# A change to a kernel

A Trainium2 kernel in raw Bass. Each change is traced through the code before it is run; then its result is given, and at the end why.

## The inputs

From the reference program:

~~~python
D_MODEL = 1024
BATCH = 1
SEQ = 512
DEPTH = 2
DEC_BATCH = 8
DEC_SEQ = 4
PAST_LEN = 512
PAGE_SIZE = 128
N_A_LAYERS = DEPTH // 2
N_B_LAYERS = DEPTH - N_A_LAYERS
D_FF = -(-8 * D_MODEL // (3 * 256)) * 256
CHUNK = 128
D_A = 2 * D_MODEL
A_GROUPS = 8
HEAD_DIM = 64
N_HEADS = D_MODEL // HEAD_DIM
N_KV_HEADS = 4
Q_PER_KV = N_HEADS // N_KV_HEADS
ROPE_DIM = HEAD_DIM // 4
ROPE_THETA = 500000.0
CMP_STRIDE = 16
CMP_LEN = 2 * CMP_STRIDE
SEL_BLOCK = 64
SEL_TOPK = 16
WINDOW = 512
Q_BLOCK = 128
N_BRANCH = 3
EPS = 1e-6
ATTN_SCALE = HEAD_DIM ** -0.5
kernel_name = 'yoco_gmlp_nsa_decode_step'
~~~

The reference program's inputs, by name, type and shape:

~~~text
x_prompt: float32 [1, 512, 1024]
x_sample: float32 [8, 4, 1024]
cache_kv_cmp: float32 [40, 128, 2, 4, 64]
cache_kv_slc: float32 [40, 128, 2, 4, 64]
state_kv_win: float32 [8, 512, 2, 4, 64]
page_table: int32 [8, 4]
norm_mix: float32 [2, 1024]
norm_ffn: float32 [2, 1024]
ffn_w_gate: float32 [2, 1024, 2816]
ffn_w_up: float32 [2, 1024, 2816]
ffn_w_down: float32 [2, 2816, 1024]
a_w_in: float32 [1, 1024, 4096]
a_ln_g: float32 [1, 2048]
a_ln_b: float32 [1, 2048]
a_w_spatial: float32 [1, 8, 128, 128]
a_b_spatial: float32 [1, 8, 128]
a_w_out: float32 [1, 2048, 1024]
kv_norm: float32 [1024]
kv_w: float32 [1024, 1536]
k_norm_cmp: float32 [64]
k_norm_slc: float32 [64]
k_norm_win: float32 [64]
cmp_pos_k: float32 [32, 64]
cmp_pos_v: float32 [32, 64]
cmp_w_k: float32 [32, 64, 64]
cmp_w_v: float32 [32, 64, 64]
b_w_in: float32 [1, 1024, 1072]
b_q_norm: float32 [1, 64]
b_w_out: float32 [1, 1024, 1024]
~~~

## The kernel

This version passes the check below. Parts that the changes do not touch are left out, as marked.

~~~python
import numpy as np
from contextlib import ExitStack
import concourse.bass as bass
from concourse import mybir
F32 = mybir.dt.float32
F32R = mybir.dt.float32r
I32 = mybir.dt.int32
ALU = mybir.AluOpType
ACT = mybir.ActivationFunctionType
AX = mybir.AxisListType
P = 128
D = 1024
KT = D // P
TP, NB, TS = 512, 8, 4
TD = NB * TS
T = TP + TD
HALF = T // 2
TT = TP // P + 1
PAD = TT * P - T
FF = 2816
DA = 2048
GA = 8
NH, NG, R, HD = 16, 4, 4, 64
NBR = 3
PAST, PAGE = 512, 128
PAGES = PAST // PAGE
NPOOL = 40
SUB, NCMP = 16, 31
NSEQ = 1 + NB
EPS = 1e-6
SCALE = HD ** -0.5
NEG = -1e30
FLOOR = -1e29
CW = 256
QT = TP // P
TILE_B = T * 4
ACTB = KT * TILE_B + PAD * 4
A_BASE = 1152
A_RAW = A_BASE
A_WH = A_RAW + 2 * KT * CW * 4
A_WL = A_WH + 2 * KT * CW * 4
A_HT = A_WL + 2 * KT * CW * 4
A_P0 = A_HT + KT * TILE_B
A_P1 = A_P0 + 2 * ACTB
A_P2 = A_P1 + 2 * ACTB
A_V = A_P2 + 2 * KT * TILE_B
A_SG = A_V + TT * DA * 4
A_C = A_SG + 2 * TILE_B
C_ID, C_ONE, C_KEPT = 0, 128, 256
C_TRIL, C_BD, C_REP, C_EARLY = 0, 128, 160, 192
C_BONE, C_CAUS, C_CMP = 0, 128, 256
# ... lines 52 to 54 left out
C_SEL = C_ROPE + TT * 16
C_HM = C_SEL + (NB // 2) * P
C_LATE = C_HM + NH
# ... lines 58 to 60 left out
    late = np.zeros((P, C_LATE), np.float32)
# ... lines 62 to 72 left out
    for qt in range(QT):
# ... lines 74 to 77 left out
    row = np.arange(P)
# ... lines 79 to 94 left out
        self.eng, self.sem, self.n, self.turn = eng, sem, 0, 0
    def put(self, ins):
        ins.then_inc(self.sem, 1)
        self.n += 1
    def settle(self):
        self.eng.wait_ge(self.sem, self.turn + self.n)
# ... lines 101 to 104 left out
        self.turn, self.at = i * per, self.n + per
# ... lines 106 to 112 left out
        self.unit = 0
        self.use = 0
        self.up = 0
    def take(self, items, units, up=0):
        at = (self.item, self.unit, self.use, self.up)
# ... lines 118 to 122 left out
def build_program(nc, x_prompt, x_sample, cache_kv_cmp, cache_kv_slc, state_kv_win, page_table,
# ... lines 124 to 131 left out
    def at(name, addr, shape, dt=F32):
        return nc.alloc_sbuf_tensor_at(name, shape, dt, offset=addr)
    def sem(name):
        return ctx.enter_context(nc.semaphore(name))
# ... lines 136 to 148 left out
    small = at("small", A_C + 1504, [P, 2, 16])
# ... lines 150 to 152 left out
    C_MS, C_RS, C_NIL = 48, 56, 64
    A_X = A_C + 1824
# ... lines 155 to 157 left out
    late = at("late", A_X, [P, C_LATE])
    hgain = at("hgain", A_X + C_LATE * 4, [P, 3, HD])
    gates = at("gates", A_X + C_LATE * 4 + 768, [P, TT, 3 * NH])
# ... lines 161 to 168 left out
    kvtok = at("kvtok", A_P2, [P, TT, NBR * 512])
    qTn = at("qTn", A_P2 + 30720, [P, KT, T])
    qTr = at("qTr", A_P2 + 30720 + KT * TILE_B, [P, KT, T])
    KTb = at("KTb", A_P2 + 30720 + 2 * KT * TILE_B, [P, 2, 2, PAST])
    knT = at("knT", A_P2 + 38912 + 2 * KT * TILE_B, [P, 2, 2, TD])
    assert A_P2 + 38912 + 2 * KT * TILE_B + 512 <= A_SG
    qtok = at("qtok", A_P0, [P, TT, D])
    gw = at("gw", A_P0 + 20480, [P, KT, 3 * NH])
    ksqt = at("ksqt", A_P0 + 22528, [P, TT, 512])
    qsqt = [at(f"qsqt{j}", A_V + 13312 + 5120 * j, [P, TT, CW]) for j in range(2)]
    gwh = at("gwh", A_V + 24576, [P, KT, 3 * NH], F32R)
    gwl = at("gwl", A_V + 26112, [P, KT, 3 * NH], F32R)
    gT = at("gT", A_V + 27648, [3 * NH, T])
    rt = at("rt", A_P0 + 32768, [P, 4, TT * NG * 8])
    assert 32768 + 16 * TT * NG * 8 <= 2 * ACTB
    W2 = at("W2", A_WH, [P, 2, SUB, HD])
    posr = at("posr", A_SG, [SUB, 2, P])
    posT = at("posT", A_SG + 1024, [P, 2, SUB])
    cbuf = [at(f"cbuf{j}", A_WH + 8192 + 8192 * j, [P, PAGES, 512]) for j in range(2)]
    T2 = at("T2", A_P1, [P, 2, NG, PAST])
    vc = at("vc", A_P0 + 20480, [NCMP, NSEQ, 256])
# ... lines 190 to 206 stand in the diff
    KTd = [KTb, at("KTd1", A_P2, [P, 2, 2, PAST])]
    gtmp = at("gtmp", A_SG + 2048, [P, NB // 2, NH, 3])
    PS = ctx.enter_context(nc.psum_tensor("PS", [P, 8, 512], F32))
    ident = cst[:, C_ID:C_ID + P]
    ones = cst[:, C_ONE:C_ONE + P]
# ... lines 212 to 229 left out
    s_out = sem("outputs_stored")
    tok_done = sem("token_major_stored")
    gate_mm, gate_done = sem("gate_products"), sem("gates_done")
    gw_hi, gw_lo, gate_st, gate_tr = sem("gate_weights_high"), sem("gate_weights_split"), sem("gates_stored"), sem("gates_turned")
    k_sq, k_ms, k_sd, k_done = sem("head_squares"), sem("head_means"), sem("head_deviations"), sem("heads_ready")
    t_done, t_evd, t_eva = sem("qk_transposed"), sem("qk_stored_dve"), sem("qk_stored_act")
    c_load = [sem("cmp_cache0"), sem("cmp_cache1")]
    c_tr, c_lo, c_up, c_mm, c_st = sem("cmp_transposed"), sem("cmp_lower"), sem("cmp_upper"), sem("cmp_products"), sem("cmp_stored")
# ... lines 238 to 244 stand in the diff
    kv_load = [sem(f"sample_cache{j}") for j in range(6)]
    d_tr, d_kd, d_ka = sem("sample_keys_transposed"), sem("sample_keys_dve"), sem("sample_keys_act")
    d_s, d_mx, d_ex, d_p = sem("sample_scores"), sem("sample_maxima"), sem("sample_exp"), sem("sample_probs")
    d_pt, d_ptd, d_pta, d_o, d_oe, d_ot, d_oh = (
        sem("sample_probsT"), sem("sample_probsT_dve"), sem("sample_probsT_act"), sem("sample_out"),
# ... lines 250 to 263 left out
    at_ffn = [take_ffn()]
    at_kv = plan.take(6, 6)
    at_q = plan.take(4, 4)
    at_wo = plan.take(4, 4)
# ... lines 268 to 276 stand in the diff
    def pair_of(c):
        return (act1, act2)[c % 2]
    def psum_u(ps, mt):
        return PS[:, 4 * ps + 2 * mt:4 * ps + 2 * mt + 2, 0:HALF]
    def cols(x, c, n=1):
        return x[:, bass.ds(c, n), :] if not isinstance(c, int) else x[:, c:c + n, :]
    block = ctx.enter_context(nc.Block())
    @block.sync
    def _(sp):
# ... lines 286 to 294 left out
        def segment(at, w, turns, c0=0, r0=0, kn=KT, w_b=None):
            item = at[0]
            with sp.Fori(0, turns) as i:
                for s in range(2):
                    if w_b is None:
                        c = sp.snap(c0 + (2 * i + s) * CW)
                        src = block_of(w, r0, kn, c)
                    else:
                        c = sp.snap(c0 + i * CW)
                        src = block_of((w, w_b)[s], r0, kn, c)
# ... lines 305 to 315 left out
        sp.dma_start(xtok[0:TD, QT, :], x_sample.rearrange("b t d -> (b t) d")).then_inc(s_x[QT], 16)
        segment(at_v, a_w_in[0], 4, c0=DA)
        for j, g in enumerate((a_ln_g, a_ln_b)):
            sp.dma_start(ln_gb[:, j, :], g.to_broadcast([P, DA])).then_inc(s_ln, 16)
# ... lines 320 to 328 left out
        sp.dma_start(a_v_sample[0].rearrange("b t d -> (b t) d"), vt[0:TD, QT, :]).then_inc(s_out, 16)
# ... lines 330 to 332 left out
        sp.dma_start(late[:, :], c_late).then_inc(s_late, 16)
        for j, g in enumerate((b_q_norm[0], k_norm_slc, k_norm_win)):
            sp.dma_start(hgain[:, j, :], g.rearrange("(o d) -> o d", o=1).to_broadcast([P, HD])).then_inc(s_late, 16)
        for g2 in range(2):
            sp.dma_start(knc[64 * g2:64 * g2 + 64, :], k_norm_cmp.rearrange("(d o) -> d o", o=1)).then_inc(s_late, 16)
# ... lines 338 to 341 left out
        sp.dma_start(gw[:, :, :], b_w_in[0][:, D:D + 3 * NH].rearrange("(k p) n -> p k n", p=P)).then_inc(s_gw, 16)
# ... lines 343 to 346 left out
        for dst, dst_s, br in ((kv_cmp_prompt, kv_cmp_sample, 0), (kv_slc_prompt, kv_slc_sample, 1),
                               (kv_win_prompt, None, 2)):
            sp.dma_start(dst[0].rearrange("(t p) a g d -> p t (a g d)", p=P),
                         kvtok[:, 0:QT, 512 * br:512 * br + 512]).then_inc(s_out, 16)
            if dst_s is not None:
                sp.dma_start(dst_s.rearrange("b t a g d -> (b t) (a g d)"),
                             kvtok[0:TD, QT, 512 * br:512 * br + 512]).then_inc(s_out, 16)
        for b in range(NB):
            sp.dma_start(kv_win_sample[b, PAST - TS:PAST].rearrange("t a g d -> t (a g d)"),
                         kvtok[TS * b:TS * b + TS, QT, 1024:1536]).then_inc(s_out, 16)
        sp.wait_ge(halves, 2 * (at_q[1] + 4))
        for j, w in enumerate((cmp_w_k, cmp_w_v)):
# ... lines 359 to 361 left out
        def pages(dst, src, b, sem_):
            for pg in range(PAGES):
                v = sp.value_load(ptab[0:1, b * PAGES + pg:b * PAGES + pg + 1], min_val=0, max_val=NPOOL - 1)
                row = src.rearrange("n s a g d -> (n s) (a g d)")[bass.ds(v * PAGE, PAGE), :]
                sp.dma_start(dst[:, pg, :], row).then_inc(sem_, 16)
        sp.wait_ge(s_ptab, 16)
        for b in range(NB):
            if b >= 2:
                sp.wait_ge(c_tr, 4 * b)
            pages(cbuf[b % 2], cache_kv_cmp, b, c_load[b % 2])
        def sample(b):
            j = b % len(slots)
# ... lines 374 to 384 stand in the diff
        sp.wait_ge(d_o, 1)
        for b in range(6, NB):
            sample(b)
        sp.wait_ge(d_o, 2)
        with sp.Fori(0, 2) as i:
            for s in range(2):
# ... lines 391 to 393 left out
                v = b_w_out[0][:, bass.ds(c, CW)].rearrange("(p g r d) n -> p g d r n", p=2, g=2, r=R)
                for g2 in range(2):
                    for p in range(2):
                        sp.dma_start(raw[64 * g2:64 * g2 + 64, s, R * p:R * p + R, :], v[p, g2]).then_inc(loaded[s], 16)
        ffn(1)
        for t in range(TT):
            m = P if t < QT else TD
            sp.wait_ge(y_evd, t + 1)
            sp.wait_ge(y_eva, t + 1)
            dst = y_prompt[0, t * P:(t + 1) * P, :] if t < QT else y_sample.rearrange("b t d -> (b t) d")
            sp.dma_start(dst, ytok[t % 2][0:m, :]).then_inc(y_st[t % 2], 16)
        sp.wait_ge(y_st[0], 48)
        sp.wait_ge(y_st[1], 32)
        sp.wait_ge(s_out, OUTS)
    @block.tensor
    def _(pe):
        def item_a(rs, ps, n, use, X, kn=KT, fresh=None):
            xh, xl = X
            def products(mt, k):
                for W, Xp, last in ((wh, xh, False), (wh, xl, False), (wl, xh, True)):
                    for h in range(2):
                        mm = pe.matmul(PS[:, 4 * ps + 2 * mt + h, 0:HALF], W[:, rs, k, mt * P:mt * P + P],
                                       Xp[:, k * T + h * HALF:k * T + h * HALF + HALF],
                                       start=(k == 0 and W is wh and Xp is xh), stop=(k == kn - 1 and last))
                if k == kn - 1:
                    mm.then_inc(halves, 1)
# ... lines 420 to 431 left out
        def item_b(rs, ps, n, use, X, kn=KT, fresh=None):
            xh, xl = X
            def products(t, k):
                a = k * T + t * P
                for Xp, W in ((xh, wh), (xh, wl), (xl, wh)):
                    mm = pe.matmul(PS[:, 4 * ps + t // 2, t % 2 * CW:t % 2 * CW + CW], Xp[:, a:a + P], W[:, rs, k, :],
# ... lines 438 to 440 left out
            if fresh is None:
                for t in range(TT):
                    if t in (0, QT):
                        pe.wait_ge(free[ps], 2 * use + (t == QT) + 1)
                    for k in range(KT):
                        mm = products(t, k)
                    if t in (QT - 1, QT):
                        mm.then_inc(halves, 1)
            else:
# ... lines 450 to 454 left out
                for t in range(1, TT, 2):
                    for k in range(KT):
                        mm = products(t, k)
                mm.then_inc(halves, 2)
        def segment(item, at, turns, X, kn=KT, fresh=None):
# ... lines 460 to 569 left out
        for br in range(2):
# ... lines 571 to 577 left out
        bank = t_bank(n)
        for br in range(2):
# ... lines 580 to 586 left out
        for t in range(TT):
            m = P if t < QT else TD
            tr = pe.transpose(PS[0:m, 0, t * 48:t * 48 + 48], gT[:, t * P:t * P + m], ident[0:3 * NH, 0:3 * NH])
        tr.then_inc(gate_tr, 1)
        def turn_queries(t, p, bank):
            m = P if t < QT else TD
            for r in range(R):
                tr = pe.transpose(PS[:, bank, r * P:r * P + m], qtok[0:m, t, (R * p + r) * P:(R * p + r + 1) * P],
# ... lines 595 to 598 left out
        for bp in range(NB // 2):
            mm = pe.matmul(PS[:, 5, 48 * bp:48 * bp + 48], late[0:TD, C_SEL + bp * P:C_SEL + (bp + 1) * P],
# ... lines 601 to 603 left out
        for j in range(2):
            tr = pe.transpose(PS[:, 0, j * SUB:j * SUB + SUB], posr[:, j, :], ident[0:SUB, 0:SUB])
# ... lines 606 to 610 left out
        for j in range(2):
            for g2 in range(2):
                for l in range(SUB):
                    mm = pe.matmul(PS[64 * g2:64 * g2 + 64, 0, j:j + 1], W2[:, j, l, :], posT[:, j, l:l + 1],
# ... lines 615 to 623 left out
        def cmp_finish(q):
            pe.wait_ge(n_sq, q + 1)
            if q >= 1:
                pe.wait_ge(n_ms, q)
                pe.wait_ge(vc_done, q)
# ... lines 629 to 631 left out
            for p in range(2):
                tr = pe.transpose(PS[0:NCMP, 7, P + p * P:2 * P + p * P], vcr[:, q, p, :], ident)
            tr.then_inc(vc_tr, 1)
        def cmp_turn(x):
# ... lines 636 to 638 left out
            for p in range(2):
# ... lines 640 to 643 left out
                for pg in range(PAGES):
                    c0 = 256 * j + P * p
                    rows = kvtok[:, pg, c0:c0 + P] if q == 0 else cbuf[(q - 1) % 2][:, pg, c0:c0 + P]
                    tr = pe.transpose(PS[:, m % 4, pg * P:pg * P + P], rows, ident)
                tr.then_inc(c_tr, 1)
        def cmp_mix(x):
# ... lines 650 to 654 left out
            for l in range(SUB):
                for g2 in range(2):
                    rows = T2[:, j, g2:NG:2, l:l + SUB * (NCMP - 1) + 1:SUB]
                    mm = pe.matmul(PS[64 * g2:64 * g2 + 64, 4 + x % 2, 0:2 * NCMP], W2[:, j, l, :], rows,
                                   start=(l == 0), stop=(l == SUB - 1))
            mm.then_inc(c_mm, 1)
        pe.wait_ge(c_fin, 1)
        cmp_turn(0)
        for x in range(2 * NSEQ):
            if x + 1 < 2 * NSEQ:
                cmp_turn(x + 1)
            if x == 1:
                pe.wait_ge(g_d, 1)
            if x >= 2 and x % 2 == 0:
                cmp_finish(x // 2 - 1)
            if 4 <= x < 4 + TQ:
# ... lines 671 to 726 stand in the diff
            C = slots[b % len(slots)]
            pe.wait_ge(kv_load[b % len(slots)], 16 * (PAGES + 1) * (b // len(slots) + 1))
            for br in range(2):
                for p in range(2):
                    if b >= 1:
                        pe.wait_ge((d_kd, d_ka)[p], 2 * (b - 1) + br + 1)
                    for pg in range(PAGES):
                        tr = pe.transpose(PS[:, 2 * br + p, pg * P:pg * P + P], C[:, br, pg, P * p:P * p + P], ident)
                    tr.then_inc(d_tr, 1)
        def d_scores(b):
            bp, s = b // 2, b % 2
            rows = slice(64 * s, 64 * s + 64)
            if bp >= 1 and s == 0:
                pe.wait_ge(d_ex, 5 * bp)
            for br in range(2):
                pe.wait_ge(d_kd, 2 * b + br + 1)
                pe.wait_ge(d_ka, 2 * b + br + 1)
                for p in range(2):
                    pe.matmul(PS[rows, 4 + br, :], Qbd[:, 1, p, b, :], KTd[s][:, br, p, :], start=(p == 0), stop=(p == 1))
# ... lines 746 to 748 left out
            for p in range(2):
                mm = pe.matmul(PS[rows, 6, 2 * TD:2 * TD + NCMP], Qbd[:, 0, p, b, :], kcr[:, 1 + b, p, :],
                               start=(p == 0), stop=(p == 1))
            mm.then_inc(d_s, 1)
        def d_turn(bp):
            pe.wait_ge(d_p, 3 * bp + 3)
            for br in range(2):
                for pg in range(PAGES):
                    c0 = br * (PAST + TD) + pg * P
                    pe.transpose(PS[:, br, pg * P:pg * P + P], PD[:, c0:c0 + P], ident)
            for br in range(2):
                c0 = br * (PAST + TD) + PAST
                pe.transpose(PS[0:TD, 2, br * P:br * P + P], PD[:, c0:c0 + TD], ident)
            c0 = 2 * (PAST + TD)
            pe.transpose(PS[0:NCMP, 2, 2 * P:3 * P], PD[:, c0:c0 + NCMP], ident).then_inc(d_pt, 1)
        def d_weigh(bp):
# ... lines 765 to 768 left out
            for s in range(2):
                C = slots[(2 * bp + s) % len(slots)]
                rows = slice(64 * s, 64 * s + 64)
                out = PS[rows, 7, 0:256]
                for br in range(2):
# ... lines 774 to 776 left out
                    c0 = 512 * (1 + br) + 256
                    pe.matmul(out, PTn[:, br, rows], kvtok[0:TD, QT, c0:c0 + 256], start=False, stop=False)
                mm = pe.matmul(out, PTn[0:NCMP, 2, rows], vc[:, 1 + 2 * bp + s, :], start=False, stop=True)
            mm.then_inc(d_o, 1)
        def d_back(bp):
            pe.wait_ge(d_oe, bp + 1)
            for p in range(2):
                tr = pe.transpose(PS[:, 7, 256 + P * p:256 + P * p + P], od[:, P * p:P * p + P], ident)
# ... lines 785 to 791 stand in the diff
        d_keys(3)
        for bp in range(NB // 2):
            if bp + 1 < NB // 2:
                d_scores(2 * bp + 2)
# ... lines 796 to 798 left out
            if 2 * bp + 4 < NB:
                d_keys(2 * bp + 4)
            d_back(bp)
            if 2 * bp + 4 < NB:
# ... lines 803 to 808 left out
        for t in range(TT):
            m = P if t < QT else TD
            for half in range(2):
                bank = 2 * (t % 4) + half
                if t >= 4:
                    pe.wait_ge((y_evd, y_eva)[half], t - 3)
                for j in range(4):
                    tr = pe.transpose(PS[0:m, bank, j * P:j * P + P], hT[:, 4 * half + j, t * P:t * P + m], ident)
                tr.then_inc(y_tr, 1)
    def turned(n):
        bank = 1 + n % 4 if n < TK + TQ else 6
# ... lines 820 to 845 left out
    def _(act):
        def split(rs, n, turn, unit=None):
# ... lines 848 to 851 left out
        def segment(at, turns, evac, tail=True):
            item, unit, use, up = at
# ... lines 854 to 928 left out
        def normalise(c):
            for t in range(TT):
                v = vt[:, t, 512 * c:512 * c + 512]
                act.activation(v, v, ACT.Identity, bias=stats[:, 40 + t:41 + t],
                               scale=stats[:, 32 + t:33 + t]).then_inc(v_norm, 1)
        normalise(0)
        for c in range(2):
            item, unit, use, up = at_mix[c]
# ... lines 937 to 965 left out
        for br in range(2):
            c0 = 512 * (1 + br)
# ... lines 968 to 972 left out
        for q in range(NG):
# ... lines 974 to 980 left out
            act.activation(qsqt[s][:, :, :].rearrange("p t (r d) -> p t r d", d=HD), query(q), ACT.Square).then_inc(k_sq, 1)
# ... lines 982 to 984 left out
        for h in range(2):
            act.wait_ge(gate_mm, h + 1)
            act.activation(gT[:, h * HALF:h * HALF + HALF], PS[0:3 * NH, 5 * h, 0:HALF], ACT.Copy).then_inc(gate_st, 1)
        def take(n):
            act.wait_ge(t_done, n + 1)
            dst, src = turned(n)
            act.activation(dst, src, ACT.Copy).then_inc(t_eva, 1)
# ... lines 992 to 999 left out
        def lower(x):
            for m in (2 * x, 2 * x + 1):
                act.wait_ge(c_tr, m + 1)
                two = T2[:, x % 2, 2 * (m % 2), :]
                act.activation(two[0:64, :], PS[0:64, m % 4, :], ACT.Copy).then_inc(c_lo, 1)
                act.activation(two[64:P, 0:PAST - SUB], PS[0:64, m % 4, SUB:PAST], ACT.Copy).then_inc(c_lo, 1)
        def cmp_finish(q):
            act.wait_ge(n_ms, q + 1)
            act.activation(krs[:, q, :, :], krs[:, q, :, :], ACT.Sqrt).then_inc(c_sq, 1)
            act.wait_ge(vc_tr, q + 1)
            act.activation(vc[:, q, :], PS[0:NCMP, 7, P:3 * P], ACT.Copy).then_inc(vc_done, 1)
        lower(0)
        for x in range(2 * NSEQ):
            if x + 1 < 2 * NSEQ:
                lower(x + 1)
            if x >= 2 and x % 2 == 0:
                cmp_finish(x // 2 - 1)
# ... lines 1017 to 1052 stand in the diff
            for br in range(2):
                act.wait_ge(d_tr, 4 * b + 2 * br + 2)
                act.activation(KTd[b % 2][:, br, 1, :], PS[:, 2 * br + 1, :], ACT.Copy).then_inc(d_ka, 1)
        def d_exps(bp):
            act.wait_ge(d_mx, bp + 1)
            W = PAST + TD
            for j, (c0, n, src, row) in enumerate(((0, PAST, PS[:, 4, :], 1), (W, PAST, PS[:, 5, :], 2),
                                                   (PAST, TD, PS[:, 6, 0:TD], 1), (W + PAST, TD, PS[:, 6, TD:2 * TD], 2),
                                                   (2 * W, NCMP, PS[:, 6, 2 * TD:2 * TD + NCMP], 0))):
                act.activation(PD[:, c0:c0 + n], src, ACT.Exp, bias=small[:, 0, 3 + row:4 + row], scale=SCALE,
                               accum_out=small[:, 0, 6 + j:7 + j]).then_inc(d_ex, 1)
# ... lines 1064 to 1068 left out
        for bp in range(NB // 2):
            act.wait_ge(d_pt, bp + 1)
            act.activation(PTd[:, 4:8, :].rearrange("p k t -> p (k t)"), PS[:, 1, :], ACT.Copy).then_inc(d_pta, 1)
# ... lines 1072 to 1074 left out
            act.activation(od[:, :], PS[:, 7, 0:256], ACT.Copy).then_inc(d_oe, 1)
# ... lines 1076 to 1078 left out
            for p in range(2):
                for g2 in range(2):
                    act.activation(head_out(oT, p, g2, bp), head_psum(p, g2), ACT.Copy).then_inc(d_oh, 1)
            if 2 * bp + 4 < NB:
                d_keys(2 * bp + 5)
        act.wait_ge(d_oh, 4 * (NB // 2))
        split(0, at_wo[0], at_wo[0] // 2)
        for k in range(KT):
            act.activation(act0[0][:, k * T:(k + 1) * T], oT[:, k, :], ACT.Copy).then_inc(o_hi, 1)
# ... lines 1088 to 1099 left out
    def _(dve):
        link = Link(dve, dstep)
# ... lines 1102 to 1105 left out
        def segment(at, turns, evac, tail=True, steps=0):
            item, unit, use, up = at
# ... lines 1108 to 1294 left out
        for br in range(2):
# ... lines 1296 to 1299 left out
        for br in range(2):
            heads(key(br), 20 * br, 1 + br)
        for br in range(2):
# ... lines 1303 to 1348 left out
        def cmp_mean(q):
            dve.wait_ge(n_sum, q + 1)
            dve.wait_ge(vc_tr, q + 1)
            dve.tensor_scalar(krs[:, q, :, :].rearrange("p a n -> p (a n)"), PS[:, 7, 0:2 * NCMP], 1.0 / HD, EPS,
                              ALU.mult, ALU.add).then_inc(n_ms, 1)
        def cmp_norm(q):
# ... lines 1355 to 1357 left out
            dve.scalar_tensor_tensor(out=k, in0=k, scalar=knc[:, :], in1=r, op0=ALU.mult, op1=ALU.mult).then_inc(n_done, 1)
        def sample_queries(kind):
            q = (qTn, qTr)[kind]
            for p in range(2):
                for g2 in range(2):
                    g = 2 * p + g2
                    dst = Qbd[64 * g2:64 * g2 + 64, kind, p, :, 16 * g:16 * g + 16].rearrange("q b (r t) -> q b r t", r=R)
                    src = q[64 * g2:64 * g2 + 64, R * p:R * p + R, TP:T].rearrange("q r (b t) -> q b r t", b=NB)
                    dve.tensor_copy(dst, src).then_inc(q_bd, 1)
        upper(0)
        for x in range(2 * NSEQ):
# ... lines 1369 to 1373 left out
            if 1 <= x <= 2 * TT and x % 2 == 1:
                dve.wait_ge(t_done, TK + 2 * t + 2)
                rope_products(rows(t), NH, t, 0)
            elif 1 <= x <= 2 * TT:
                link.settle()
                rope_sums(rows(t), NH, t, 0)
                link.settle()
                dve.memset(small[:, 1, 2:3], 0.0).then_inc(k_done, 1)
            dve.wait_ge(c_mm, x + 1)
            q = x // 2
            dst = (kcr, vcr)[x % 2][:, q, :, :].rearrange("p a n -> p (a n)")
            dve.tensor_scalar(dst, PS[:, 4 + x % 2, 0:2 * NCMP], cbias[:, x % 2:x % 2 + 1], None, ALU.add).then_inc(c_st, 1)
            if x % 2 == 0:
                dve.wait_ge(c_st, x + 1)
                dve.tensor_tensor(ksq[:, q, :, :], kcr[:, q, :, :], kcr[:, q, :, :], ALU.mult).then_inc(n_sq, 1)
                if x >= 2:
                    cmp_norm(q - 1)
            if x == 4 + TQ:
                link(dve.memset(Qbd[:, :, :, :, :], 0.0))
                sample_queries(0)
            if x == 5 + TQ:
                dve.wait_ge(t_evd, (TK + TQ + 1) // 2)
                dve.wait_ge(t_eva, (TK + TQ) // 2 + TQ)
# ... lines 1397 to 1439 stand in the diff
                dve.wait_ge(s_out, OUTS)
            for br in range(2):
                dve.wait_ge(d_tr, 4 * b + 2 * br + 1)
                dve.tensor_copy(KTd[b % 2][:, br, 0, :], PS[:, 2 * br, :]).then_inc(d_kd, 1)
        def d_maxima(bp):
            dve.wait_ge(d_s, 2 * bp + 2)
            w = PS[:, 5, 0:TS]
            link.put(dve.tensor_tensor(w, w, late[:, C_WIN:C_WIN + TS], ALU.add))
            v = PS[:, 6, 0:2 * TD].rearrange("p (b t) -> p b t", b=2)
            link(dve.tensor_tensor(v, v, late[:, C_NEW + bp * TD:C_NEW + (bp + 1) * TD].unsqueeze(1).to_broadcast([P, 2, TD]), ALU.add))
            link.put(dve.tensor_reduce(small[:, 1, 2:4], v, AX.X, ALU.max))
            link.put(dve.tensor_reduce(small[:, 0, 0:1], PS[:, 6, 2 * TD:2 * TD + NCMP], AX.X, ALU.max))
            link(dve.tensor_reduce(small[:, 1, 0:2], PS[:, 4:6, :], AX.X, ALU.max))
            link(dve.tensor_tensor(small[:, 0, 1:3], small[:, 1, 0:2], small[:, 1, 2:4], ALU.max))
            dve.tensor_scalar(small[:, 0, 3:6], small[:, 0, 0:3], FLOOR, -SCALE, ALU.max, ALU.mult).then_inc(d_mx, 1)
        def d_scale(bp):
            dve.wait_ge(d_ex, 5 * bp + 5)
            f = small[:, 1, 4:7]
# ... lines 1458 to 1462 left out
            for j, (c0, n) in enumerate(((2 * W, NCMP), (0, W), (W, W))):
                v = PD[:, c0:c0 + n]
                dve.tensor_scalar(v, v, small[:, 1, 4 + j:5 + j], None, ALU.mult).then_inc(d_p, 1)
# ... lines 1466 to 1470 left out
        for bp in range(NB // 2):
# ... lines 1472 to 1475 left out
            dve.tensor_copy(PTn[0:NCMP, 2, :], PS[0:NCMP, 2, 2 * P:3 * P]).then_inc(d_ptd, 1)
            if bp + 1 < NB // 2:
                d_maxima(bp + 1)
            if 2 * bp + 4 < NB:
# ... lines 1480 to 1482 left out
        for k in range(KT):
            dve.wait_ge(o_hi, k + 1)
            dve.tensor_tensor(act0[1][:, k * T:(k + 1) * T], oT[:, k, :], act0[0][:, k * T:(k + 1) * T].bitcast(F32),
                              ALU.subtract).then_inc(o_lo, 1)
# ... lines 1487 to 1489 left out
        ffn(1)
        for t in range(TT):
            m = P if t < QT else TD
            dve.wait_ge(y_tr, 2 * t + 1)
# ... lines 1494 to 1499 stand in the diff
          'kv_norm', 'kv_w', 'k_norm_cmp', 'k_norm_slc', 'k_norm_win', 'cmp_pos_k', 'cmp_pos_v', 'cmp_w_k', 'cmp_w_v',
          'b_w_in', 'b_q_norm', 'b_w_out']
OUTPUTS = [("y_prompt", (1, TP, D)), ("y_sample", (NB, TS, D)),
           ("kv_cmp_prompt", (1, TP, 2, NG, HD)), ("kv_cmp_sample", (NB, TS, 2, NG, HD)),
           ("kv_slc_prompt", (1, TP, 2, NG, HD)), ("kv_slc_sample", (NB, TS, 2, NG, HD)),
           ("kv_win_prompt", (1, TP, 2, NG, HD)), ("kv_win_sample", (NB, PAST, 2, NG, HD)),
           ("a_v_sample", (1, NB, TS, DA))]
# ... lines 1507 to 1521 left out
~~~

## The check

Each version is built for the chip and then run in the instruction-level simulator with its race detector on. The run must end, and the outputs must be finite and agree with the reference within bounds. A version can fail by a data race, a semaphore race, a deadlock, NaN or inf, wrong values, a read of memory that it has not written, or a refusal by the build. The simulator fills memory that was never written with NaN and refuses most reads of bytes that still belong to an earlier tile.

## Change 1, to the kernel above

~~~diff
--- before.py
+++ after.py
@@ -190,17 +190,21 @@
     kcr = at("kcr", A_P0 + 29696, [P, NSEQ, 2, NCMP])
     vcr = at("vcr", A_P1 + 16384, [P, NSEQ, 2, NCMP])
     ksq = at("ksq", A_P1 + 18688, [P, NSEQ, 2, NCMP])
-    krs = at("krs", A_P1 + 20992, [P, NSEQ, 2, NCMP])
+    krs = at("krs", A_WH + 24576, [P, NSEQ, 2, NCMP])
     oT = at("oT", A_P1, [P, KT, T])
-    PTs = at("PTs", A_P1 + KT * TILE_B, [P, 2, PAST])
-    PTc = at("PTc", A_P1 + KT * TILE_B + 4096, [NCMP, P])
-    Qbd = at("Qbd", A_P1 + 23552, [P, 2, 2, NB, 64])
-    PB = [at(f"PB{j}", A_P0 + 4224 * j, [P, 2 * PAST + 32]) for j in range(3)]
+    Qbd = at("Qbd", A_P1 + 21504, [P, 2, 2, NB, 64])
+    PB = at("PB", A_P0, [P, 4, 2, PAST])
+    ecmp = at("ecmp", A_P0 + 8192, [P, 4, NH, 32])
+    vcz = at("vcz", A_P0 + 16384, [P, NG, R, HD])
+    PTs = [at(f"PTs{j}", a, [P, 2, PAST]) for j, a in enumerate((A_SG, A_P1 + 17408, A_P1 + 29696))]
+    PTc = kvtok[:, 0:QT, 0:NG * P]
+    hst = at("hst", A_P1 + 33792, [P, 4, 8])
+    cstat = at("cstat", A_P1 + 33920, [P, 2, 4, NH])
     PD = at("PD", A_P0, [P, 2 * (PAST + TD) + 32])
     PTd = at("PTd", A_P0 + 4608, [P, 8, P])
     PTn = at("PTn", A_P0 + 8704, [TD, 3, P])
     od = at("od", A_P0 + 10240, [P, 256])
-    assert 3 * 4224 <= 20480 and A_P0 + 29696 + 2232 <= A_P1 and 23552 + 8192 <= 2 * ACTB
+    assert A_P0 + 29696 + 2232 <= A_P1 and 34432 <= 2 * ACTB
     slots = [at(f"cache{j}", a, [P, 2, PAGES, 512])
              for j, a in enumerate((A_WH, A_WL, A_RAW, A_P2 + 30720, A_P2 + 30720 + 16384, A_P2 + 8192))]
     ytok = [at(f"ytok{j}", A_P1 + 4096 * j, [P, D]) for j in range(2)]
@@ -238,7 +242,10 @@
     c_ss, c_sd, c_fin = sem("cmp_position_products"), sem("cmp_positions_turned"), sem("cmp_bias_ready")
     n_sq, n_sum, n_ms, n_done = sem("cmp_squares"), sem("cmp_square_sums"), sem("cmp_mean_squares"), sem("cmp_keys_ready")
     vc_tr, vc_done = sem("cmp_values_transposed"), sem("cmp_values_ready")
-    a_s, a_mx, a_ex, a_p = sem("scores_done"), sem("row_maxima"), sem("exponentials"), sem("probs_scaled")
+    a_s, a_mx, a_ex, a_f, a_p = sem("scores_done"), sem("row_maxima"), sem("exponentials"), sem("inverse_sums"), sem("probs_scaled")
+    z_set, z_fill, b_s, b_sh, b_ex, b_p, b_pt, b_pe = (
+        sem("block_buffers_zeroed"), sem("block_values_placed"), sem("block_scores"), sem("block_scores_shifted"),
+        sem("block_exponentials"), sem("block_probs"), sem("block_probs_transposed"), sem("block_probsT_stored"))
     a_pt, a_ptd, a_pta, a_o, a_oh = (sem("probs_transposed"), sem("probsT_dve"), sem("probsT_act"),
                                      sem("heads_out"), sem("heads_stored"))
     q_bd, g_sel, g_d = sem("sample_queries"), sem("sample_gate_rows"), sem("sample_gates")
@@ -268,9 +275,14 @@
     at_ffn.append(take_ffn())
     ITEMS = plan.item
     BEFORE_NORM = [at_mixd[1], at_ffn[0]["down", 2], at_wo]
-    UNITS = QT * NH
-    def unit_of(u):
-        return u // NH, u % NH
+    PAIRS = QT * NH // 2
+    HALVES = 2 * PAIRS
+    def pair(u):
+        return u // (NH // 2), u % (NH // 2) // R, u % R
+    def block_column(qt, p, r):
+        return qt % 2 * 2 * R + p * R + r
+    def head(p, g2, r):
+        return (2 * p + g2) * R + r
     TK, TQ = 5, 2 * TT
     T_END = TK + 2 * TQ
     OUTS = 16 * (NB + 1 + 5 + NB)
@@ -374,11 +386,11 @@
             pages(slots[j][:, 0], cache_kv_slc, b, kv_load[j])
             sp.dma_start(slots[j][:, 1],
                          state_kv_win[b].rearrange("(g p) a h d -> p g (a h d)", p=PAGE)).then_inc(kv_load[j], 16)
-        sp.wait_ge(c_mm, 2 * NSEQ)
+        sp.wait_ge(n_done, NSEQ)
         sp.wait_ge(w_ready, at_wo[0] + 2)
         for b in range(3):
             sample(b)
-        sp.wait_ge(a_o, UNITS)
+        sp.wait_ge(a_o, HALVES)
         sp.wait_ge(s_out, OUTS)
         for b in range(3, 6):
             sample(b)
@@ -671,56 +683,80 @@
                 turn_roped(x - 4)
             cmp_mix(x)
         cmp_finish(NSEQ - 1)
-        def unit(u):
-            qt, h = unit_of(u)
-            g, r = h // R, h % R
-            return qt, g, r, g // 2, g % 2
-        def scores(u):
-            qt, g, r, p, g2 = unit(u)
-            lo, hi = 64 * g2, 64 * g2 + 64
-            q_cols = slice(qt * P, qt * P + P)
-            if u >= 2:
-                pe.wait_ge(a_ex, 3 * (u - 1))
-            for br in range(2):
-                pe.matmul(PS[:, 2 * (u % 2) + br, 0:(qt + 1) * P], qTr[lo:hi, R * p + r, q_cols],
-                          KTb[lo:hi, br, p, 0:(qt + 1) * P], start=True, stop=True)
-            if u >= 1:
-                pe.wait_ge(a_ex, 3 * (u - 1) + 1)
-            pe.matmul(PS[:, 4, 0:NCMP], qTn[lo:hi, R * p + r, q_cols], kcr[lo:hi, 0, p, :],
-                      start=True, stop=True).then_inc(a_s, 1)
-        def turn_probs(u):
-            qt, g, r, p, g2 = unit(u)
-            pe.wait_ge(a_p, 3 * u + 3)
-            for br in range(2):
+        def block_scores():
+            for qt in range(QT):
+                for p in range(2):
+                    for r in range(R):
+                        for g2 in range(2):
+                            lo, hi = 64 * g2, 64 * g2 + 64
+                            bank, c0 = 4 + 2 * (qt // 2) + g2, 32 * block_column(qt, p, r)
+                            mm = pe.matmul(PS[:, bank, c0:c0 + NCMP], qTn[lo:hi, R * p + r, qt * P:qt * P + P],
+                                           kcr[lo:hi, 0, p, :], start=True, stop=True)
+            mm.then_inc(b_s, 1)
+        def block_turn():
+            pe.wait_ge(b_p, 1)
+            for qt in range(QT):
+                for g in range(NG):
+                    c = block_column(qt, g // 2, 0)
+                    tr = pe.transpose(PS[:, 4 + qt, g * P:g * P + P],
+                                      ecmp[:, 2 * (qt // 2) + g % 2, c:c + R, :].rearrange("p r n -> p (r n)"), ident)
+                tr.then_inc(b_pt, 1)
+        def scores(v):
+            (qt, p, r), br = pair(v // 2), v % 2
+            if v >= 2:
+                pe.wait_ge(a_ex, 2 * (v - 1))
+            for g2 in range(2):
+                lo, hi = 64 * g2, 64 * g2 + 64
+                mm = pe.matmul(PS[:, 2 * br + g2, 0:(qt + 1) * P], qTr[lo:hi, R * p + r, qt * P:qt * P + P],
+                               KTb[lo:hi, br, p, 0:(qt + 1) * P], start=True, stop=True)
+            mm.then_inc(a_s, 1)
+        def turn_probs(v):
+            qt = pair(v // 2)[0]
+            pe.wait_ge(a_p, 2 * v + 2)
+            for g2 in range(2):
+                e = 2 * v + g2
+                if e >= 3:
+                    pe.wait_ge((a_pta, a_ptd)[(e - 3) % 2], (e - 3) // 2 + 1)
+                else:
+                    pe.wait_ge(b_pe, QT)
                 for kt in range(qt + 1):
-                    pe.transpose(PS[:, 5 + br, kt * P:kt * P + P], PB[u % 3][:, br * PAST + kt * P:br * PAST + kt * P + P], ident)
-            if u == 0:
-                pe.wait_ge(n_ms, NSEQ)
-                pe.wait_ge(vc_done, NSEQ)
-            if u >= 1:
-                pe.wait_ge(a_oh, u)
-            pe.transpose(PS[0:NCMP, 7, 0:P], PB[u % 3][:, 2 * PAST:2 * PAST + NCMP], ident).then_inc(a_pt, 1)
-        def weigh(u):
-            qt, g, r, p, g2 = unit(u)
-            out = PS[64 * g2:64 * g2 + 64, 7, P:2 * P]
-            pe.wait_ge(a_ptd, 2 * u + 2)
-            pe.wait_ge(a_pta, u + 1)
-            for br in range(2):
-                for kt in range(qt + 1):
-                    c0 = 512 * (1 + br) + 256 + HD * g
-                    pe.matmul(out, kvtok[:, kt, c0:c0 + HD], PTs[:, br, kt * P:kt * P + P],
-                              start=(br == 0 and kt == 0), stop=False)
-            pe.matmul(out, vc[:, 0, HD * g:HD * g + HD], PTc[:, :], start=False, stop=True).then_inc(a_o, 1)
+                    tr = pe.transpose(PS[:, 5 + e % 3, kt * P:kt * P + P], PB[:, v % 4, g2, kt * P:kt * P + P], ident)
+                tr.then_inc(a_pt, 1)
+        def weigh(v):
+            u, br = v // 2, v % 2
+            qt, p, r = pair(u)
+            c = P * (u % 2)
+            pe.wait_ge(a_pta, v + 1)
+            pe.wait_ge(a_ptd, v + 1)
+            if br == 0 and u >= 2:
+                pe.wait_ge(a_oh, u - 1)
+            for kt in range(qt + 1):
+                for g2 in range(2):
+                    c0 = 512 * (1 + br) + 256 + HD * (2 * p + g2)
+                    mm = pe.matmul(PS[64 * g2:64 * g2 + 64, 4, c:c + P], kvtok[:, kt, c0:c0 + HD],
+                                   PTs[v % 3][:, g2, kt * P:kt * P + P], start=(br == 0 and kt == 0), stop=False)
+            if br == 1:
+                for g2 in range(2):
+                    g = 2 * p + g2
+                    mm = pe.matmul(PS[64 * g2:64 * g2 + 64, 4, c:c + P], vcz[:, g, r, :], PTc[:, qt, g * P:g * P + P],
+                                   start=False, stop=True)
+            mm.then_inc(a_o, 1)
         pe.wait_ge(t_evd, (TK + TQ + 1) // 2)
         pe.wait_ge(t_eva, (TK + TQ) // 2 + TQ)
         pe.wait_ge(n_done, 1)
-        for i in range(UNITS + 3):
-            if i < UNITS:
+        pe.wait_ge(n_ms, NSEQ)
+        pe.wait_ge(vc_done, NSEQ)
+        block_scores()
+        for i in range(HALVES + 5):
+            if i < HALVES:
                 scores(i)
-            if i >= 3:
-                weigh(i - 3)
-            if 2 <= i < UNITS + 2:
-                turn_probs(i - 2)
+            if i == 2:
+                block_turn()
+                pe.wait_ge(z_fill, R)
+            if i >= 5:
+                weigh(i - 5)
+            if 3 <= i < HALVES + 3:
+                turn_probs(i - 3)
         pe.wait_ge(q_bd, 8)
         pe.wait_ge(n_done, NSEQ)
         def d_keys(b):
@@ -785,7 +821,7 @@
             tr.then_inc(d_ot, 1)
         d_keys(0)
         d_keys(1)
-        pe.wait_ge(a_oh, UNITS)
+        pe.wait_ge(a_oh, PAIRS)
         d_scores(0)
         d_scores(1)
         d_keys(2)
@@ -1017,36 +1053,45 @@
             if 4 <= x < 4 + TQ:
                 take(TK + TQ + x - 4)
         cmp_finish(NSEQ - 1)
-        def exps(u):
-            qt, par = unit_of(u)[0], u % 2
-            row = PB[u % 3]
+        act.wait_ge(z_set, 2)
+        for r in range(R):
+            act.activation(vcz[32 * r:32 * r + NCMP, :, r, :], vc[:, 0, :].rearrange("n (g d) -> n g d", g=NG),
+                           ACT.Copy).then_inc(z_fill, 1)
+        def exps(v):
+            qt, br = pair(v // 2)[0], v % 2
             W = (qt + 1) * P
-            act.wait_ge(a_mx, u + 1)
-            if u >= 3:
-                act.wait_ge(a_pt, u - 2)
-            for j, (dst, src) in enumerate(((row[:, 2 * PAST:2 * PAST + NCMP], PS[:, 4, 0:NCMP]),
-                                            (row[:, 0:W], PS[:, 2 * par, 0:W]),
-                                            (row[:, PAST:PAST + W], PS[:, 2 * par + 1, 0:W]))):
-                act.activation(dst, src, ACT.Exp, bias=small[:, par, 3 + j:4 + j], scale=SCALE,
-                               accum_out=small[:, par, 6 + j:7 + j]).then_inc(a_ex, 1)
+            act.wait_ge(a_mx, v + 1)
+            if v >= 4:
+                act.wait_ge(a_pt, 2 * v - 6)
+            for g2 in range(2):
+                act.activation(PB[:, v % 4, g2, 0:W], PS[:, 2 * br + g2, 0:W], ACT.Exp, bias=hst[:, v % 4, 2 + g2:3 + g2],
+                               scale=SCALE, accum_out=hst[:, v % 4, 4 + g2:5 + g2]).then_inc(a_ex, 1)
         def heads_out(u):
-            qt, h = unit_of(u)
-            g, r = h // R, h % R
-            lo = 64 * (g % 2)
-            act.wait_ge(a_o, u + 1)
-            act.activation(oT[lo:lo + 64, R * (g // 2) + r, qt * P:qt * P + P], PS[lo:lo + 64, 7, P:2 * P],
-                           ACT.Copy).then_inc(a_oh, 1)
-        def probs_turned(u):
-            W = (unit_of(u)[0] + 1) * P
-            act.wait_ge(a_pt, u + 1)
-            act.activation(PTs[:, 0, 0:W], PS[:, 5, 0:W], ACT.Copy).then_inc(a_pta, 1)
-        for i in range(UNITS + 3):
-            if i >= 3:
-                heads_out(i - 3)
-            if i < UNITS:
+            qt, p, r = pair(u)
+            c = P * (u % 2)
+            act.wait_ge(a_o, 2 * u + 2)
+            act.activation(oT[:, R * p + r, qt * P:qt * P + P], PS[:, 4, c:c + P], ACT.Copy).then_inc(a_oh, 1)
+        def probs_turned(v):
+            u = v // 2
+            W = (pair(u)[0] + 1) * P
+            act.wait_ge(a_pt, 2 * v + 1)
+            if v >= 3:
+                act.wait_ge(a_o, v - 2)
+            act.activation(PTs[v % 3][:, 0, 0:W], PS[:, 5 + 2 * v % 3, 0:W], ACT.Copy).then_inc(a_pta, 1)
+        act.wait_ge(b_sh, 1)
+        act.activation(ecmp[:, :, :, 0:NCMP], ecmp[:, :, :, 0:NCMP], ACT.Exp, scale=SCALE).then_inc(b_ex, 1)
+        for i in range(HALVES + 6):
+            if i < HALVES:
                 exps(i)
-            if 2 <= i < UNITS + 2:
-                probs_turned(i - 2)
+            if i == 1:
+                act.wait_ge(s_out, OUTS)
+                for qt in range(QT):
+                    act.wait_ge(b_pt, qt + 1)
+                    act.activation(PTc[:, qt, :], PS[:, 4 + qt, :], ACT.Copy).then_inc(b_pe, 1)
+            if i >= 6 and i % 2 == 0:
+                heads_out((i - 6) // 2)
+            if 3 <= i < HALVES + 3:
+                probs_turned(i - 3)
         def d_keys(b):
             if b == 1:
                 act.wait_ge(s_out, OUTS)
@@ -1397,43 +1442,63 @@
                 sample_queries(1)
         cmp_mean(NSEQ - 1)
         cmp_norm(NSEQ - 1)
-        for i in range(UNITS + 2):
-            new, old, par = i < UNITS, 1 <= i <= UNITS, i % 2
-            qt = unit_of(i)[0]
-            f = small[:, 1 - par, 9:12]
-            S2 = PS[:, 2 * par:2 * par + 2, :]
-            c = PS[:, 4, 0:NCMP]
-            if new:
-                dve.wait_ge(a_s, i + 1)
-                d = S2[:, :, qt * P:qt * P + P]
-                link.put(dve.tensor_tensor(d, d, late[:, C_CAUS:C_CAUS + P].unsqueeze(1).to_broadcast([P, 2, P]), ALU.add))
-                link.put(dve.tensor_tensor(c, c, late[:, C_CMP + qt * NCMP:C_CMP + (qt + 1) * NCMP], ALU.add))
-            if old:
-                dve.wait_ge(a_ex, 3 * i)
-                link.put(dve.tensor_scalar(f, small[:, 1 - par, 6:9], 1e-30, None, ALU.max))
-            link.settle()
-            if new:
-                link.put(dve.tensor_reduce(small[:, par, 1:3], S2[:, :, 0:(qt + 1) * P], AX.X, ALU.max))
-                link.put(dve.tensor_reduce(small[:, par, 0:1], c, AX.X, ALU.max))
-            if old:
-                link.put(dve.reciprocal(f, f))
-            link.settle()
-            if new:
-                dve.tensor_scalar(small[:, par, 3:6], small[:, par, 0:3], FLOOR, -SCALE, ALU.max, ALU.mult).then_inc(a_mx, 1)
-            if old:
-                u = i - 1
-                t, h = unit_of(u)
-                W = (t + 1) * P
-                link(dve.tensor_tensor(f, f, gates[:, t, 3 * h:3 * h + 3], ALU.mult))
-                for j, (c0, n) in enumerate(((2 * PAST, NCMP), (0, W), (PAST, W))):
-                    v = PB[u % 3][:, c0:c0 + n]
-                    dve.tensor_scalar(v, v, f[:, j:j + 1], None, ALU.mult).then_inc(a_p, 1)
-            if i >= 2:
-                u = i - 2
-                W = (unit_of(u)[0] + 1) * P
-                dve.wait_ge(a_pt, u + 1)
-                dve.tensor_copy(PTs[:, 1, 0:W], PS[:, 6, 0:W]).then_inc(a_ptd, 1)
-                dve.tensor_copy(PTc[:, :], PS[0:NCMP, 7, 0:P]).then_inc(a_ptd, 1)
+        def maxima(v):
+            qt, br = pair(v // 2)[0], v % 2
+            st = hst[:, v % 4, :]
+            S2 = PS[:, 2 * br:2 * br + 2, :]
+            d = S2[:, :, qt * P:qt * P + P]
+            dve.wait_ge(a_s, v + 1)
+            link(dve.tensor_tensor(d, d, late[:, C_CAUS:C_CAUS + P].unsqueeze(1).to_broadcast([P, 2, P]), ALU.add))
+            link(dve.tensor_reduce(st[:, 0:2], S2[:, :, 0:(qt + 1) * P], AX.X, ALU.max))
+            dve.tensor_scalar(st[:, 2:4], st[:, 0:2], FLOOR, -SCALE, ALU.max, ALU.mult).then_inc(a_mx, 1)
+        def inverse_sums(v):
+            f = hst[:, v % 4, 6:8]
+            dve.wait_ge(a_ex, 2 * v + 2)
+            link(dve.tensor_scalar(f, hst[:, v % 4, 4:6], 1e-30, None, ALU.max))
+            dve.reciprocal(f, f).then_inc(a_f, 1)
+        def probs_turned(v):
+            u = v // 2
+            W = (pair(u)[0] + 1) * P
+            dve.wait_ge(a_pt, 2 * v + 2)
+            if v >= 3:
+                dve.wait_ge(a_o, v - 2)
+            dve.tensor_copy(PTs[v % 3][:, 1, 0:W], PS[:, 5 + (2 * v + 1) % 3, 0:W]).then_inc(a_ptd, 1)
+        e = ecmp[:, :, :, 0:NCMP]
+        top, f = cstat[:, 0, :, :], cstat[:, 1, :, :]
+        def spread(x):
+            return x.unsqueeze(3).to_broadcast([P, 4, NH, NCMP])
+        dve.wait_ge(z_set, 2)
+        dve.wait_ge(b_s, 1)
+        for bank in range(4):
+            qt = bank // 2 * 2
+            mask = late[:, C_CMP + qt * NCMP:C_CMP + (qt + 2) * NCMP].rearrange("p (q n) -> p q n", q=2)
+            link.put(dve.tensor_tensor(
+                ecmp[:, bank, :, :].rearrange("p (q h) n -> p q h n", q=2)[:, :, :, 0:NCMP],
+                PS[:, 4 + bank, :].rearrange("p (q h n) -> p q h n", q=2, n=32)[:, :, :, 0:NCMP],
+                mask.unsqueeze(2).to_broadcast([P, 2, 2 * R, NCMP]), ALU.add))
+        link.settle()
+        link(dve.tensor_reduce(top, e, AX.X, ALU.max))
+        link(dve.tensor_scalar(top, top, FLOOR, None, ALU.max))
+        dve.tensor_tensor(e, e, spread(top), ALU.subtract).then_inc(b_sh, 1)
+        maxima(0)
+        dve.wait_ge(b_ex, 1)
+        link(dve.tensor_reduce(f, e, AX.X, ALU.add))
+        link(dve.tensor_scalar(f, f, 1e-30, None, ALU.max))
+        link(dve.reciprocal(f, f))
+        for bank in range(4):
+            qt, g2 = bank // 2 * 2, bank % 2
+            g = gates[:, qt:qt + 2, :].rearrange("p q (x g r j) -> p (q x) g r j", x=2, g=2, r=R)[:, :, g2, :, 0]
+            x = f[:, bank, :].rearrange("p (q r) -> p q r", r=R)
+            link.put(dve.tensor_tensor(x, x, g, ALU.mult))
+        link.settle()
+        dve.tensor_tensor(e, e, spread(f), ALU.mult).then_inc(b_p, 1)
+        for i in range(HALVES + 3):
+            if 1 <= i < HALVES:
+                maxima(i)
+            if 1 <= i <= HALVES:
+                inverse_sums(i - 1)
+            if i >= 3:
+                probs_turned(i - 3)
         W = PAST + TD
         def d_keys(b):
             if b == 1:
@@ -1494,6 +1559,18 @@
             if t >= 2:
                 dve.wait_ge(y_st[t % 2], 16 * (t // 2))
             dve.tensor_copy(ytok[t % 2][0:m, 0:512], PS[0:m, 2 * (t % 4), :]).then_inc(y_evd, 1)
+    @block.gpsimd
+    def _(pool):
+        pool.wait_ge(t_eva, (TK + TQ) // 2 + TQ)
+        pool.memset(ecmp[:, :, :, :], 0.0).then_inc(z_set, 1)
+        pool.memset(vcz[:, :, :, :], 0.0).then_inc(z_set, 1)
+        for v in range(HALVES):
+            (qt, p, r), br = pair(v // 2), v % 2
+            pool.wait_ge(a_f, v + 1)
+            for g2 in range(2):
+                x = PB[:, v % 4, g2, 0:(qt + 1) * P]
+                c = 3 * head(p, g2, r) + 1 + br
+                pool.tensor_scalar(x, x, hst[:, v % 4, 6 + g2:7 + g2], gates[:, qt, c:c + 1], ALU.mult, ALU.mult).then_inc(a_p, 1)
     ctx.close()
 INPUTS = ['x_prompt', 'x_sample', 'cache_kv_cmp', 'cache_kv_slc', 'state_kv_win', 'page_table', 'norm_mix', 'norm_ffn',
           'ffn_w_gate', 'ffn_w_up', 'ffn_w_down', 'a_w_in', 'a_ln_g', 'a_ln_b', 'a_w_spatial', 'a_b_spatial', 'a_w_out',
~~~

### Trace

1. Hunks in order.
 - Layout: `krs` moves to `A_WH + 24576` and `Qbd` to `A_P1 + 21504`. `PB` becomes four slots. `ecmp`, `vcz`, three `PTs`, `hst` and `cstat` are new, and `PTc` becomes a view of `kvtok`.
 - Semaphores: `a_f`, `z_set`, `z_fill` and the `b_*` set are added.
 - Indices: `PAIRS`=32, `HALVES`=64, plus `pair`, `block_column` and `head`.
 - SP: waits become `n_done` NSEQ and `a_o` HALVES.
 - PE: block scores use banks 4-7, scores banks 0-3, probability transposes banks 5-7, head outputs bank 4. The sample phase waits `a_oh` PAIRS.
 - ACT, DVE: loops rebuilt per half.
 - Pool: a new stream of two memsets and the scaling.

2. Space. TILE_B is 2176 and ACTB 17792, so A_WH=17536, A_WL=33920, A_P0=67712, A_P1=103296.
 - `krs` covers 42112 to 44344. `cbuf[1]` ends at exactly 42112, so they touch without overlapping.
 - Slot 1 of `slots` (33920 to 50304) covers `krs`. `sp.wait_ge(n_done, NSEQ)` holds that load until the last `cmp_norm`.
 - In A_P1, `Qbd` ends at 29696, `PTs[2]` at 33792, `hst` at 33920 and `cstat` at 34432, against 35584.

3. Does `PTs[1]` (A_P1+17408 to 21504) damage `vcr` or `ksq`? It is first written after `a_pt`. PE passed `n_ms` NSEQ and `vc_done` NSEQ before `block_scores()`, so their readers are done. `PTs[0]` at A_SG covers `posT` and `gtmp`, consumed by the time PE passed `g_d` at x=1.

4. `ecmp` (A_P0+8192, 8192 bytes) is the same memory as `PB` slots 2 and 3. Can exps(2) overwrite it early? ACT at i=1 waits `b_pt` up to 4, so every `block_turn` transpose has read `ecmp` before exps(2) at i=2. The Pool memsets wait `t_eva` 17, the last roped transpose copy, after which `qtok` is dead.

5. Compressed-block contents.
 - `block_column` gives 0..15, times 32 columns, filling one bank.
 - The two `g2` row halves go to different banks.
 - Column 31 of each block stays zero from the memset.
 - `vcz` is nonzero only in rows 32r..32r+30 for its r, matching the transposed layout, so K=128 selects one head.
 - DVE indexes bank = 2*(qt//2)+g2, as PE does. The gate view merges q stride 48 with x stride 24 evenly.

6. `PTc` overwrites the compressed K/V columns of `kvtok`. Are they still being stored? ACT has `act.wait_ge(s_out, OUTS)` first; `weigh` reads columns from 512 up.

7. Start-up: could it deadlock?
 - PE issues block scores, then scores(0) and scores(1); scores(2) waits `a_ex` 2.
 - DVE raises `b_sh`, runs maxima(0) and waits `b_ex`.
 - ACT exponentiates `ecmp`, then exps(0) meets `a_mx` 1.
 - DVE reaches `b_p`, PE turns blocks, and ACT copies them after exps(1), which needs maxima(1) at DVE i=1, with `a_s` 2 already given.

 No cycle appears.

8. Steady state, v=10.
 - scores(10) waits `a_ex` 18, which is exps(8), the same banks.
 - exps(10) waits `a_pt` 14, which is turn_probs(6), the same `PB` slot.
 - turn_probs(10) has e=20 and 21, banks 7 and 5. They wait `a_ptd` 9 and `a_pta` 10, the copies of e=17 and 18 from those banks.
 - `probs_turned(10)` waits `a_o` 8, weigh(7), the last reader of `PTs[1]`.

 At the end weigh(63) is at PE i=68 and heads_out(31) at ACT i=68. The counts match.

9. Pool scaling reads `PB`, `hst` and `gates`, all SBUF, after `a_f`. The transpose waits `a_p` 2v+2. Reuse of an `hst` slot's sums is held by exps(v) waiting `a_pt`, which follows `a_p`.

10. Bank 4 carries head outputs, double-buffered by columns: `c = P * (u % 2)`, not by bank. ACT reads `PS[:, 4, c:c + P]` over all partitions while PE may write the other 128 columns of the same bank and quadrants. Which wait keeps PE's weigh(2u+2) behind `heads_out(u)`?
 - The only `a_oh` wait in `weigh` is `if br == 0 and u >= 2: pe.wait_ge(a_oh, u - 1)`. For pair u+1 it asks for `a_oh` ≥ u, i.e. heads_out(u-1). For pair 1 there is none.
 - Take u=0. heads_out(0) runs at ACT i=6 once `a_o` is 2, given by weigh(1) at PE i=6.
 - PE then does turn_probs(3). It needs `a_p` 8, `a_ptd` 2 and `a_pta` 3; the last is probs_turned(2) at ACT i=5, before heads_out(0).
 - scores(7) needs `a_ex` 12, exps(5), also ACT i=5.
 - weigh(2) at PE i=7 needs `a_pta` 3 and `a_ptd` 3, again before heads_out(0).

 Nothing orders weigh(2)'s write to bank 4 after ACT's read of bank 4.

11. Does disjointness of columns excuse it? The Trainium skill's PSUM page says a TensorE write with a ScalarE access in one bank and quadrant collides even at disjoint columns, with `PSUM_COLLISION` and wrong data for the reader. Both accesses here cover all four quadrants.

12. The removed code had a wait for this: `pe.wait_ge(a_oh, u)` before the transpose into bank 7, holding PE off that bank until heads_out(u-1) finished. `cmp_mean` still waits `vc_tr` before reading other columns of bank 7. The new one-pair slack drops that protection.

13. Later phases: `a_oh` PAIRS precedes `d_scores(0)`, so banks 4 to 6 are handed over cleanly.

14. Weighing: layout, counts, reuse and start-up close. One fault remains, present from the first pair onward: PE writes bank 4 for pair u+1 unordered against ACT's copy of pair u from bank 4. The forecast is a PSUM bank conflict reported as a race, the remaining doubt being whether the checker compares whole banks or only addresses.

Verdict before the run: it fails with a data race (chance of passing: 27 in 100).

### Result

The version failed with a data race.

~~~text
PsumBankConflict: PSUM bank conflict (core 0): Activation READ(PS) and the earlier PE WRITE(PS) both use PSUM bank 4, partitions 0-31, and nothing orders them: the earlier instruction is PE instruction #8142 and engine Activation is only synchronized with PE instructions through #8137.
Prior Instruction I-7572 :  PE Matmult wait:S[probsT_dve]>=3 out=[dt.float32@PS_set+2176:[[4096, 64], [1, 128]]] in=[dt.float32@PTs2_114_set:[[1024, 128], [1, 128]], dt.float32@kvtok_82_set+768:[[7680, 128], [1, 64]]] start_tensor_calc=True stop_tensor_calc=False tile_size=(128, 64) tile_position=(0, 0) 
Current Instruction I-12163 : ACT Activation wait:S[heads_out]>=2 out=[dt.float32@oT_107_set:[[4352, 128], [1, 128]]] in=[dt.float32@PS_set+2048:[[4096, 128], [1, 128]], 0, 1, 0] func=ActivationFunctionType.Copy  update:S[heads_stored]++1
~~~

## Trying a fix

Step 10 found this fault: PE's Matmult at PS+2176 waiting `probsT_dve` 3 is weigh(2), columns 128-255 of bank 4; the Activation waiting `heads_out` 2 is heads_out(0). With scores and transposes holding the other banks, `weigh` must wait `a_oh` for u.

~~~diff
--- before.py
+++ after.py
@@ -729,6 +729,6 @@
             pe.wait_ge(a_pta, v + 1)
             pe.wait_ge(a_ptd, v + 1)
-            if br == 0 and u >= 2:
-                pe.wait_ge(a_oh, u - 1)
+            if br == 0 and u >= 1:
+                pe.wait_ge(a_oh, u)
             for kt in range(qt + 1):
                 for g2 in range(2):
~~~

The first product of pair u now follows heads_out(u-1), so ACT's copy and PE's writes in bank 4 are ordered for every pair. The new risk is a deadlock: weigh(2u+2) at PE i=2u+7 needs heads_out(u) at ACT i=2u+6, which needs only weigh(2u+1), while exps(2u+6) before it needs scores(2u+6) and turn_probs(2u+2), all issued earlier. A fault hidden in later phases remains possible but less likely. Chance of passing: 83 in 100.

The patched version passed the check.

The run confirms that this order is enough for the check; the patched version was not run on a chip. The patch cures the fault and adds no more order than bank 4 needs. It gives up the overlap of one pair's first products with ACT's copy of the pair before. `c = P * (u % 2)` stays, though the wait leaves the column double buffer without a purpose.

## Why change 1 failed

The rule is one of PSUM: TensorE and ScalarE need an order between their accesses to one bank and quadrant, by the message and by the Trainium skill's PSUM page, disjoint columns included. Before the change, `pe.wait_ge(a_oh, u)` in `turn_probs` supplied it for bank 7. A chip would be at risk too: by that page, overlapping accesses raise `PSUM_COLLISION` and the reader mostly gets wrong data.

The trace in hindsight. The forecast was right. Step 10 decided it: it followed `weigh(2)` against `heads_out(0)` through `a_pta` 3, `a_ptd` 3 and `a_ex` 12. Recounted: `a_oh` ≥ u for pair u+1 does mean `heads_out(u-1)`; the bank and semaphore values for v=10 and the addresses in step 2 hold. Step 14's doubt about banks against addresses is settled: columns 0-127 and 128-255 were reported as one bank. Step 3 on `posT`, `gtmp` and `g_d`, and step 4 on `qtok` being dead after `t_eva` 17, lean partly on left-out lines; the patched version passed with both as they were.

To carry over. When a change double-buffers PSUM by column halves of one bank, check that a wait orders the producer's next write and the other engine's read of that bank wherever they share a quadrant, because disjoint columns do not separate the accesses of two engines to one bank and quadrant.
